# A change to a kernel

A Trainium2 kernel in Tile. Each change is traced through the code before it is run; then its result is given, and at the end why.

## The inputs

From the reference program:

~~~python
D_MODEL = 1024
BATCH = 1
SEQ = 512
DEPTH = 2
N_A_LAYERS = max(1, DEPTH // 2)
N_B_LAYERS = DEPTH - N_A_LAYERS
SSM_GROUP = 16
SSM_GROUPS = D_MODEL // SSM_GROUP
SSM_STATE = 64
STEP_MIN = 1e-3
STEP_MAX = 1e-1
N_HEADS = 16
QK_NOPE_DIM = 64
QK_ROPE_DIM = 32
QK_DIM = QK_NOPE_DIM + QK_ROPE_DIM
V_DIM = 64
Q_LORA_RANK = 384
KV_LORA_RANK = 256
ROPE_THETA = 10000.0
Q_BLOCK = 128
D_FF = -(-8 * D_MODEL // (3 * 256)) * 256
EPS = 1e-6
NEG_INF = -1e30
HEAD_DIM = 64
D_MIX = D_MODEL
HA = (D_MIX // 2) // (2 * HEAD_DIM)
HB = (D_MIX // 4) // HEAD_DIM
HC = (D_MIX // 4) // HEAD_DIM
WA = HA * 2 * HEAD_DIM
WB = HB * HEAD_DIM
WC = HC * HEAD_DIM
ROT_DIM = HEAD_DIM // 4
ROPE_THETA_2 = 500000.0
LN_EPS = 1e-5
SUBLN_EPS = 1e-5
DEEPNORM_ALPHA = (2 * DEPTH) ** 0.25
DEEPNORM_BETA = (8 * DEPTH) ** -0.25
SPLIT_SIZES = (WA, WA, WA, WA, WB, WB, WB, HB, WB, WC, WC, WC, WC)
VALUE_SEGMENTS = (2, 6, 11)
D_IN = sum(SPLIT_SIZES)
_drawn_inputs = setup_inputs
def setup_inputs(seed=0):
    out = dict(first_inputs(seed))
    for name, value in second_inputs(seed + 1).items():
        if name != "x":
            out[name + "_2"] = value
    return out
def setup_inputs(seed=0):
    import zlib
    import numpy as np
    out = dict(_drawn_inputs(seed))
    spreads = {}
    factors = {'mix_norm': 5.955,
     'ffn_norm': 2.876,
     'ssm_lambda_re': 8.0,
     'ssm_b_re': 3.227,
     'ssm_b_im': 3.226,
     'ssm_c_re': 3.194,
     'ssm_c_im': 3.221,
     'kv_in_norm': 8.0,
     'mla_kv_a_norm': 8.0,
     'mla_k_nope_norm': 8.0,
     'mla_k_rope_norm': 8.0,
     'mla_q_a_norm': 8.0,
     'mla_q_nope_norm': 8.0,
     'mla_q_rope_norm': 8.0,
     'ln_in_g_2': 2.726,
     'b_forget_2': 52.044,
     'lambda_q1_2': 2.934,
     'lambda_k1_2': 2.923,
     'lambda_q2_2': 8.0,
     'lambda_k2_2': 2.732,
     'subln_g_2': 8.0}
    for name, (base, spread) in spreads.items():
        noise = np.random.default_rng([zlib.crc32(name.encode()), seed]).standard_normal(out[name].shape)
        drawn = base * np.exp(spread * noise) if base else spread * noise
        out[name] = jnp.asarray(drawn.astype(out[name].dtype))
    for name, factor in factors.items():
        out[name] = (out[name] * factor).astype(out[name].dtype)
    return out
~~~

## The kernel

This version passes the check below. Parts that the changes do not touch are left out, as marked.

~~~python
import math
import re
from collections import deque
from contextlib import ExitStack
from itertools import chain, cycle
import numpy as np
import concourse.bass as bass
import concourse.tile as tile
from concourse import mybir
F32 = mybir.dt.float32
F32R = mybir.dt.float32r
BF16 = mybir.dt.bfloat16
# ... lines 13 to 16 left out
P = 128
D = 1024
S = 512
NB = S // P
# ... lines 21 to 24 left out
NCH = S // T8
# ... lines 26 to 34 left out
TWO_PI_2 = float(np.float32(np.round((2 * math.pi - 6.28125) * 2.0**21) / 2.0**21))
# ... lines 36 to 38 left out
_COLS = {}
def _col_layout():
    at = 0
# ... lines 42 to 46 left out
    ):
        _COLS[name] = (at, n)
        at += n
    return at
NCOL = _col_layout()
_ROWS = {}
def _row_layout():
    at = 0
    for name, n in (("g_qr", 32), ("g_kr", 32), ("bf0", 4), ("bf1", 4)):
        _ROWS[name] = (at, n)
        at += n
    return at
NROW = _row_layout()
class Plan:
# ... lines 61 to 65 left out
    EVERY_TABLE = (AF.Copy, AF.Identity, AF.Square)
# ... lines 67 to 85 left out
        self.first, self.urgent, self.before = set(), False, 0.0
    def switch(self, close, open):
# ... lines 88 to 99 left out
        self.ops.append((self.NONE, 0.0, 0.0, deps, self.clock, fn, 0.0, 0.0, None))
# ... lines 101 to 109 left out
    def region(ap):
# ... lines 111 to 118 left out
        row = math.prod(t.shape[1:]) * 4 // b
        p, lo = divmod(ap.offset, row)
        hi = lo
        for step, n in pat[1:]:
            lo += min(0, step * (n - 1))
            hi += max(0, step * (n - 1))
        return t.name, p, p + pat[0][1], lo * b, (hi + 1) * b
    def cost(self, eng, name, a, k, out, ins):
        n = max(math.prod(v.shape[1:]) for v in [out] + ins)
        if eng == self.PE:
            m, n = a[1], math.prod(out.shape[1:])
            if name == "transpose":
                t = n * 2 / 2400.0
            elif m.dtype == F32R:
                t = max(n, 256) / 2400.0
            else:
                t = n / 2400.0 * (1 if m.dtype == BF16 else 4)
                if k.get("tile_position") and k["tile_position"][1]:
                    t = 0.016
            return (t + 0.003,) * 2
        if eng == self.DVE:
            t = 0.068 + n / 960.0 + (0.012 if k.get("accum_out") is not None else 0)
            if name in ("tensor_scalar", "scalar_tensor_tensor") and any(v.shape[1:] == (1,) for v in ins):
                t += 0.06
            if name == "tensor_scalar" and out.space != bass.MemoryType.PSUM and n > 64 and all(v.space != bass.MemoryType.PSUM for v in ins):
                t = 0.12 + n / 1920.0
            return t, t
        if eng == self.ACT:
            t = (0.05 if any(v.space == bass.MemoryType.PSUM for v in ins) else 0.10) + n * 0.00083
            t += 0.08 if any(v.shape[1:] == (1,) for v in ins) else 0
            t += 0.10 if k.get("accum_out") is not None else 0
            return t, t
        if eng == self.POOL:
            if a[-1] is ALU.pow:
                t = 0.3 + n * 0.165
            elif name == "memset":
                t = 0.04 + n * 0.0008
            elif name == "affine_select":
                t = 0.05 + n * 0.0015
            else:
                t = 0.15 + n * 0.0021
            return t, t
        by = math.prod(out.shape) * 4
        return 0.45, by / 360e3 * (2 if min(self.run(out), self.run(ins[0])) < 128 else 1)
    @staticmethod
    def run(ap):
        n = 1
        for step, m in reversed(ap.dims[1:] if isinstance(ap, View) else ap.ap):
# ... lines 167 to 170 left out
    def add(self, eng, name, f, a, k, table=None):
        isap = lambda v: isinstance(v, (View, bass.AP))
        outs = [v for v in list(a[:1]) + [k.get("accum_out")] if isap(v)]
        ins = [v for v in list(a[1:]) + [v for x, v in k.items() if x != "accum_out"] if isap(v)]
# ... lines 175 to 179 left out
        on_chip = lambda v: isinstance(v, View) or type(v.tensor).__name__ == "Tile"
        reads = [self.region(v) for v in ins if on_chip(v)]
        writes = [self.region(v) for v in outs if on_chip(v)]
        if table is not None:
            if table != self.table or name != "activation":
                self.table = table
                writes.append(("table", 0, 1, 0, 1))
            else:
                reads.append(("table", 0, 1, 0, 1))
# ... lines 189 to 202 left out
        for g in {v.slot.group for v in ins + outs if isinstance(v, View)}:
            lag.update((d, 0.3) for d in g.gate)
            g.used.append(i)
        for r in reads:
            self.mem[r[0]][1].append((r, i))
# ... lines 208 to 211 left out
        hold, done = self.cost(eng, name, a, k, outs[0] if outs else None, ins) if outs else (1.3, 1.3)
        real = lambda v: v.real() if isinstance(v, View) else v
        load, rows, idle = 0.0, 0.0, None
        if eng == self.PE:
            rows = a[1].shape[0] / P
            if name == "matmul" and k["start"] and self.filler is not None:
                idle = self.fillers(a[0], {o for r in writes for o in back[r]})
            load = a[1].shape[-1] / 1200.0 * (0.25 if a[1].dtype == BF16 else 1)
        self.ops.append((eng, hold, done, lag, self.clock,
# ... lines 221 to 226 left out
    def fillers(self, out, deps):
        if len(out.shape) != 2 or out.offset >= math.prod(out.tensor.shape[1:]):
            return None
        z, n, mm = self.filler, min(P, out.shape[1]), self.tensor.real.matmul
        deps = deps | {o for _, o in self.mem[self.region(z)[0]][0]}
        return deps, lambda: mm(out[:, :n], z[:, : out.shape[0]], z[:, :n], start=True, stop=True)
    def emit(self):
        order = self.schedule()
        for i in order:
            n, j = self.fills.get(i, (0, i))
            for _ in range(n):
# ... lines 238 to 240 left out
    def schedule(self):
        ops, N = self.ops, len(self.ops)
        succ = [[] for _ in range(N)]
        for i, o in enumerate(ops):
            for d, lag in o[3].items():
                succ[d].append((i, lag))
        due = [0.0] * N
        for i in range(N - 1, -1, -1):
            eng, hold, done = ops[i][:3]
            due[i] = min((due[s] - done - lag for s, lag in succ[i]), default=1e9)
            if eng == self.PE or not succ[i]:
                due[i] = min(due[i], ops[i][4])
        best = None
        for _ in range(self.ROUNDS):
# ... lines 255 to 267 stand in the diff
            if not left[i]:
                ready[ops[i][0]].append(i)
        order, end, before = [], [0.0] * N, 0.0
        self.fills, recent, work = {}, deque(), 0.0
        wait, places = [len(o[8][0]) if o[8] else 0 for o in ops], {}
        frees = [[] for _ in range(N)]
        for i, o in enumerate(ops):
            for d in o[8][0] if o[8] else ():
                frees[d].append(i)
        while len(order) < N:
            t, e = min((max(free[e], min(at[i] for i in ready[e])), e) for e in range(6) if ready[e])
            if e == self.PE:
                i = min((i for i in ready[e] if at[i] <= t + 1e-9),
                        key=lambda i: (due[i] + self.SWITCH * max(0.0, ops[i][6] - before), i))
                t, before = max(t, free[e] + ops[i][6] - before), ops[i][1]
                while recent and recent[0][0] < t - self.TICK:
                    work -= recent.popleft()[1]
                if t - free[e] > self.FILL + 0.15 and places:
                    j = min(places, key=places.get)
                    back = max(free[e], places[j])
                    n = min(int((t - back - 0.1) / self.FILL), math.ceil((self.FLOOR * self.TICK - work) / self.FILL))
                    if n > 0:
                        self.fills[i] = n, j
# ... lines 291 to 296 stand in the diff
            else:
                i = min((i for i in ready[e] if at[i] <= t + 1e-9), key=lambda i: (due[i], i))
            ready[e].remove(i)
            hold, done = ops[i][1:3]
            if e == self.PE:
                hold, done = hold * rate, done * rate
            free[e], end[i] = t + hold, t + done
            if e == self.SP:
                end[i] = dma = max(t + 1.1, dma) + done
            order.append(i)
            for j in frees[i]:
                wait[j] -= 1
                if not wait[j]:
                    places[j] = end[i] + 0.25
            for s, lag in succ[i]:
                left[s] -= 1
                at[s] = max(at[s], end[i] + lag)
                if not left[s]:
                    ready[ops[s][0]].append(s)
        return order, end
    def backward(self, end, succ):
        ops, N, T = self.ops, len(self.ops), max(end)
        left = [len(s) for s in succ]
        free, at, ready, dma = [0.0] * 6, [0.0] * N, [[] for _ in range(6)], 0.0
        for i in range(N):
            if not left[i]:
                ready[ops[i][0]].append(i)
        start, n = [0.0] * N, 0
        tail = [at[i] + o[2] - o[1] for i, o in enumerate(ops)]
        while n < N:
            t, e = min((max(free[e], min(tail[i] for i in ready[e])), e) for e in range(6) if ready[e])
            i = max((i for i in ready[e] if tail[i] <= t + 1e-9), key=lambda i: (end[i], i))
# ... lines 329 to 331 left out
            if e == self.SP:
                dma = max(at[i], dma) + done
# ... lines 334 to 336 left out
            for d, lag in ops[i][3].items():
                left[d] -= 1
                at[d] = max(at[d], back + lag)
                tail[d] = at[d] + ops[d][2] - ops[d][1]
                if not left[d]:
                    ready[ops[d][0]].append(d)
        return start
class Group:
    def __init__(self, plan, name):
        self.plan, self.name, self.slots, self.used, self.gate = plan, name, [], [], []
    def make(self, shape, dtype, name):
        n = math.prod(shape[1:])
        slot = Slot(self, f"{self.name}_{len(self.slots)}", n, dtype)
        self.slots.append(slot)
        return View(slot, [(n, P), (1, n)], 0, dtype, ()).shaped(shape)
# ... lines 352 to 360 left out
        self.group, self.name, self.n, self.dtype = group, name, n, dtype
class View:
    space = bass.MemoryType.SB
    def __init__(self, slot, dims, offset, dtype, path):
        self.slot, self.dims, self.offset, self.dtype, self.path = slot, dims, offset, dtype, path
        self.shape = tuple(n for _, n in dims)
# ... lines 367 to 380 left out
    def __getitem__(self, key):
        keys = key if isinstance(key, tuple) else (key,)
        dims, off = [], self.offset
        for x, (step, n) in zip(keys, self.dims):
# ... lines 385 to 390 left out
            dims.append((step * s, m))
        return self.step(dims + self.dims[len(keys) :], off, "__getitem__", key)
    def bitcast(self, dtype):
        v = self.step(self.dims, self.offset, "bitcast", dtype)
        v.dtype = dtype
        return v
    def unsqueeze(self, axis):
        return self.step(self.dims[:axis] + [(0, 1)] + self.dims[axis:], self.offset, "unsqueeze", axis)
    def to_broadcast(self, shape):
        return self.step([(s if n == m else 0, m) for (s, n), m in zip(self.dims, shape)], self.offset, "to_broadcast", shape)
    def rearrange(self, pattern, **sizes):
        left, right = ([g.strip("() ").split() for g in re.findall(r"\([^)]*\)|\S+", side)] for side in pattern.split("->"))
        dims = {}
        for names, (step, n) in zip(left, self.dims):
            known = math.prod(sizes.get(x, 1) for x in names)
            for x in reversed(names):
                m = sizes.get(x, n // known)
                dims[x] = (step, m)
                step *= m
        out = [(dims[g[-1]][0], math.prod(dims[x][1] for x in g)) for g in right]
        return self.step(out, self.offset, "rearrange", pattern, **sizes)
    def shaped(self, shape):
        v = self[: shape[0], : math.prod(shape[1:])]
        if len(shape) > 2:
            names = [f"a{i}" for i in range(len(shape) - 1)]
            v = v.rearrange(f"p ({' '.join(names)}) -> p {' '.join(names)}", **dict(zip(names[1:], shape[2:])))
        return v
class Rings:
    def __init__(self, make):
        self.make, self.rings = make, {}
    def tile(self, shape, dtype, name=None, tag=None, bufs=1):
        if tag is None:
            return self.make(shape, dtype, name)
        r = self.rings.setdefault(tag, [0, []])
        k = r[0] % bufs
        r[0] += 1
        n = math.prod(shape[1:])
        if k == len(r[1]):
            r[1].append(self.make([P, n], dtype, f"{tag}_r{k}"))
        t = r[1][k]
        assert t.dtype == dtype, tag
        return t.shaped(shape) if isinstance(t, View) else t[: shape[0], :n]
class Choice:
    def __init__(self, a, b, tags):
        self.a, self.b, self.tags = a, b, tags
    def tile(self, shape, dtype, name=None, tag=None, bufs=1):
        return (self.b if tag in self.tags else self.a).tile(shape, dtype, name, tag, bufs)
class Net:
    def __init__(self, ctx, tc, A, out, dbg=None, stop=None):
# ... lines 440 to 446 left out
        E = ctx.enter_context
# ... lines 448 to 450 left out
        ps = E(tc.tile_pool(name="ps", bufs=1, space=bass.MemoryType.PSUM))
        self.bank = [ps.tile([P, 512], F32, name=f"bank{i}") for i in range(8)]
    def fixed(self, name):
        pool = self.ctx.enter_context(self.tc.tile_pool(name=name, bufs=1))
        return Rings(lambda shape, dtype, name: pool.tile(shape, dtype, name=self.n(name)))
    def n(self, s):
        self.uid += 1
        return f"{s}_{self.uid}"
# ... lines 459 to 465 left out
    def col(self, name, j=0):
        at, _ = _COLS[name]
        return self.cols[:, at + j : at + j + 1]
    def colv(self, name):
        at, n = _COLS[name]
        return self.cols[:, at : at + n]
    def row(self, name, a=0, b=None):
        at, n = _ROWS[name]
        return self.rows[:, at + a : at + (n if b is None else b)]
    def dump(self, name, tiles):
        if name in self.dbg:
            d = self.dbg[name]
            for j, t in enumerate(tiles):
# ... lines 479 to 490 left out
    def warm(self, z):
        self.nc.vector.memset(z, 0.0)
        p = self.psum("o")
        for _ in range(5):
            self.nc.tensor.matmul(p[:, :256], z[:, :P], z[:, :256], start=True, stop=True)
    def load_x(self):
        nc = self.nc
        self.x = []
        for j in range(KC):
            t = self.xp.tile([P, S], F32, name=f"x{j}")
            nc.sync.dma_start(t, self.A["xT"][j])
            self.x.append(t)
# ... lines 503 to 513 left out
    def wconv(self, raw, ncol, gain=None, cuts=1):
# ... lines 515 to 517 left out
        if gain is not None:
            k = gain.shape[-1]
# ... lines 520 to 523 left out
        for c in range(0, ncol, w):
            p = slice(c, c + w)
            nc.scalar.activation(hi[:, p], raw[:, p], AF.Copy)
            nc.vector.tensor_tensor(lo[:, p], raw[:, p], hi[:, p], ALU.subtract)
        return hi, lo
    def split_gain(self, src, hi, lo, g):
        nc = self.nc
        if g is None:
            nc.scalar.activation(hi, src, AF.Copy)
            nc.vector.tensor_tensor(lo, src, hi, ALU.subtract)
        else:
            nc.scalar.activation(hi, src, AF.Copy, scale=g)
            nc.vector.scalar_tensor_tensor(lo, src, g, hi, ALU.mult, ALU.subtract)
    def hilo(self):
        if self.ring is not None:
# ... lines 539 to 550 left out
    def fm_gen(self, wd, mt, xs, evac, gain=None, order=None, w=None):
# ... lines 552 to 555 left out
        for a, k in enumerate(order):
            while callable(xs[k]) and xs[k]() is None:
# ... lines 558 to 563 left out
    def gemm_fm(self, wd, mt, xs, gain=None):
        got = []
        for _ in self.fm_gen(wd, mt, xs, got.append, gain):
            pass
        return got[0]
    def gemm_half(self, wd, mt, xs, h):
# ... lines 570 to 574 left out
        for k, (xh, xl) in enumerate(xs):
# ... lines 576 to 578 left out
    def fm_halves(self, wd, mts, xs):
        ws = [self.wsplit(wd[mt], KC * P) for mt in mts]
        ps = [self.psum("g") for _ in mts]
        for t in HALF:
            for (hi, lo), p in zip(ws, ps):
                for k, (xh, xl) in enumerate(xs):
                    c = slice(k * P, (k + 1) * P)
                    self.mm3(p[:, t], hi[:, c], lo[:, c], xh[:, t], xl[:, t], k == 0, k == KC - 1)
            yield ps
    def later(self, ticks, fn):
        self.deferred.append([ticks, fn])
    def tick(self):
# ... lines 591 to 594 left out
        for _, fn in due:
            fn()
    def flush(self, fill=()):
        for _ in fill:
# ... lines 599 to 601 left out
    def run_steps(self, steps):
        for fn, fill, n in steps:
            fn()
            for _ in range(n):
# ... lines 606 to 608 left out
    def drain(gens):
        for g in gens:
            for _ in g:
                pass
    @staticmethod
    def weave(steps, gens, units):
# ... lines 615 to 618 left out
        for i, st in enumerate(steps):
# ... lines 620 to 624 left out
        for _ in f:
            pass
    def stat_add(self, key, src, j, square=True, eng=None, buf=None):
# ... lines 628 to 637 left out
        if square:
            q = self.xp.tile([P, S], F32, name=self.n("sq"), tag="sq", bufs=1) if buf is None else buf
# ... lines 640 to 648 left out
    def rsqrt(self, out, ms):
        nc, n = self.nc, ms.shape[-1]
# ... lines 651 to 653 left out
        V = nc.vector
        t = self.small(4 if n <= 4 else 16, "nw")[:, :n]
        nc.scalar.activation(out, ms, AF.Ln)
        nc.scalar.activation(out, out, AF.Exp, scale=-0.5)
# ... lines 658 to 665 left out
    def bcast(self, pool, c, bufs=2):
# ... lines 667 to 683 left out
        V = nc.vector
# ... lines 685 to 698 left out
    def v_sincos(self, pool, x, w, keep=None):
# ... lines 700 to 702 left out
        V = nc.vector
# ... lines 704 to 720 left out
        cs = (keep or pool).tile([P, w], F32, name=self.n("vcos"))
# ... lines 722 to 733 left out
    def s5_params(self, pool, prm):
        nc, A = self.nc, self.A
        V, G = nc.vector, nc.gpsimd
# ... lines 737 to 743 left out
        sn, cs = self.v_sincos(pool, th, w)
# ... lines 745 to 841 left out
        V = self.nc.vector
# ... lines 843 to 860 left out
        pp = pool.tile([P, 4, 2, P], F32, name=self.n("P"), tag="s5P", bufs=1)
# ... lines 862 to 905 left out
    def s5_x(self, pool, m, us, pt):
        nc, V, G = self.nc, self.nc.vector, self.nc.gpsimd
# ... lines 908 to 915 left out
        cs, sn = (tab[:, :, a : a + 1].to_broadcast([P, 4, 2, NCH]) for a in range(2))
# ... lines 917 to 966 left out
    def layer0_mix(self, pool):
        nc, tc, A = self.nc, self.tc, self.A
        V, G = nc.vector, nc.gpsimd
# ... lines 970 to 997 left out
        for tag, bufs in (("s5Q", 3),) * 3 + (("s5PT", 2),):
# ... lines 999 to 1017 left out
        self.drain(self.s5_table(pool, i, G) for i in range(2))
# ... lines 1019 to 1124 left out
    def ffn(self, fp, wgu, wdn, xg, after=None, norm=None, nxt=None):
# ... lines 1126 to 1177 left out
    def rope_first(self, pool, keep):
# ... lines 1179 to 1188 left out
        sn, cs = self.v_sincos(pool, ang, NB * 16, keep)
# ... lines 1190 to 1223 left out
    def layer1_mix(self, mh, xs):
        tc, A = self.tc, self.A
        nc = self.nc
        V, G, SC = nc.vector, nc.gpsimd, nc.scalar
# ... lines 1228 to 1231 left out
        vt = mh.tile([P, NB, 3, 256], F32, name="vt")
# ... lines 1233 to 1243 left out
        def load_group(g):
            wkv[g] = self.wsplit(A["w_kvb"][g], 1024)
            for at, n in ((0, 768), (768, 384)):
# ... lines 1247 to 1249 left out
                V.tensor_tensor(l, raw[:, :n], h, ALU.subtract)
        def inv_root(E, y, s):
            n = y.shape[-1]
            if E is G:
# ... lines 1254 to 1264 left out
        def kv_part(g, b, E, bank="g"):
# ... lines 1266 to 1272 left out
            SC.activation(kn, pk[:, 0:256], AF.Copy)
            SC.activation(vt[:, b, g % 3], pk[:, 256:512], AF.Copy, scale=skv[:, b : b + 1])
            SC.activation(sqk, kn, AF.Square, scale=skv[:, b : b + 1])
# ... lines 1276 to 1282 left out
            for e in range(2):
                r = slice(64 * e, 64 * e + 64)
                SC.activation(kt[e][r, slot, t], tp[r, 0:256].rearrange("p (j t) -> p j t", j=2), AF.Copy)
        def q_part(g, b, E):
# ... lines 1287 to 1293 left out
            SC.activation(qr, pq[:, 0:384], AF.Copy)
            SC.activation(sqq, qr, AF.Square, scale=sq[:, b : b + 1])
# ... lines 1296 to 1308 left out
            E.tensor_tensor(d3(ro, 32)[:, :, 0:16], d3(rc, 32)[:, :, 0:16], d3(rs, 32)[:, :, 16:32], ALU.subtract)
# ... lines 1310 to 1317 left out
            SC.activation(qt[0][0:96, slot, t], tp[0:96, 0:256].rearrange("p (j t) -> p j t", j=2),
                          AF.Copy, scale=gq[0:96, 0:1])
# ... lines 1320 to 1334 left out
        for a, f in enumerate((rcos, rsin)):
            for h in range(2):
                V.scalar_tensor_tensor(
                    qcs[:, :, a, 16 * h : 16 * h + 16], f, 1.0 / math.sqrt(96),
                    self.row("g_qr", 16 * h, 16 * h + 16).unsqueeze(1).to_broadcast([P, NB, 16]),
                    ALU.mult, ALU.mult)
        def latent(key, ps, gname, cs):
            for m, p in enumerate(ps):
# ... lines 1343 to 1345 left out
                cs.append((hi, lo))
        def latent_scale(key, nt):
            ps = self.psum("o")
            self.colsum(ps, key)
            m1, m2, s2 = (mh.tile([P, NB], F32, name=self.n(key)) for _ in range(3))
            V.tensor_tensor(m1, ps[:, 0:NB], s1q, ALU.mult)
# ... lines 1352 to 1356 left out
        *_, rp = self.thin(mh, A["w_kr"], 32, self.colv("g_kvin"))
# ... lines 1358 to 1362 left out
        ssk, rk = self.small(), self.small()
# ... lines 1364 to 1366 left out
        self.rsqrt(rk, ssk)
        V.tensor_tensor(kr, kr, rk.unsqueeze(2).to_broadcast([P, NB, 32]), ALU.mult)
        V.tensor_tensor(kr, kr, self.row("g_kr").unsqueeze(1).to_broadcast([P, NB, 32]), ALU.mult)
# ... lines 1370 to 1373 left out
        V.tensor_tensor(kr[:, :, 0:16], kr2[:, :, 0:16], kr3[:, :, 16:32], ALU.subtract)
# ... lines 1375 to 1381 left out
        pq.append(qa(2))
# ... lines 1383 to 1387 left out
        SC.activation(krt[0:32], tp[0:32], AF.Copy)
# ... lines 1389 to 1393 left out
        for at, n in ((0, 768), (768, 384)):
            raw = self.wload(A["w_qb"][0][:, at : at + n], n)
            h, l = (w.rearrange("p a b -> p (a b)")[:, at : at + n] for w in qw[0])
            SC.activation(h, raw[:, :n], AF.Copy)
            V.tensor_tensor(l, raw[:, :n], h, ALU.subtract)
# ... lines 1399 to 1402 left out
        def attend(t):
# ... lines 1404 to 1406 left out
            ps = [self.psum("s") for _ in range(2)]
            for e in range(2):
                r = slice(0, 96) if e == 0 else slice(0, P)
                mm(ps[e][:, :n], qt[e][r, slot, i * P : n], kt[e][r, slot, :n], start=True, stop=True)
            sm = self.small(2, "es")
            e2 = [tk() for _ in range(2)]
            for e in range(2):
                self.softmax_exp(e2[e], ps[e], i, sm[:, e : e + 1])
# ... lines 1415 to 1418 left out
            for e in range(2):
# ... lines 1420 to 1425 left out
                else:
                    SC.activation(o[:, :n], tp[:, :n], AF.Copy)
                pt.append(o)
# ... lines 1429 to 1431 left out
            for j in range(i + 1):
                for e in range(2):
                    h = (2 * pr + e) % 4
                    mm(po[64 * e : 64 * e + 64, i * P : (i + 1) * P],
                       vt[:, j, pr // 2 % 3, h * 64 : h * 64 + 64], pt[e][:, j * P : (j + 1) * P],
# ... lines 1437 to 1455 left out
        self.dump("o1", [h for h, _ in os])
# ... lines 1457 to 1480 left out
    def ln_half(self, pool, h, g, b, hs=None, out=None):
        nc, V, G = self.nc, self.nc.vector, self.nc.gpsimd
# ... lines 1483 to 1486 left out
        for a, (j, src) in enumerate(pairs):
# ... lines 1488 to 1494 left out
        V.tensor_tensor(v, v, m2, ALU.subtract)
        self.rsqrt(c[:, 0:2], v)
        V.tensor_tensor(c[:, 2:4], mu, c[:, 0:2], ALU.mult)
        if h and out is not None:
            nc.behind(self.stored)
        yield
        p = [self.psum("s") for _ in range(2)]
# ... lines 1502 to 1504 left out
        nc.scalar.activation(bc, p[1][:, :256], AF.Copy)
        for m in range(KC):
# ... lines 1507 to 1509 left out
            (G if m in (GS, GT)[h] else V).tensor_tensor(x, x, bc, ALU.subtract)
            bias, gain = self.col(b, m), self.col(g, m)
            if out is not None:
                nc.scalar.activation(x, x, AF.Identity, bias=bias, scale=gain)
# ... lines 1514 to 1517 left out
            nc.scalar.activation(hi, x, AF.Identity, bias=bias, scale=gain)
            (G if m in (GA, GB)[h] else V).tensor_scalar(x, x, gain, bias, ALU.mult, ALU.add)
            V.tensor_tensor(lo, x, hi, ALU.subtract)
    def halves(self, add, order, pool, g, b, hs=None, out=None, nxt=None):
        norm, start = [], None
        for h in range(2):
            for a, m in enumerate((range(KC), order)[h]):
# ... lines 1525 to 1531 left out
        for _ in range(2):
# ... lines 1533 to 1538 left out
    def lambdas(self, bp):
        nc, V = self.nc, self.nc.vector
        lam = bp.tile([P, 2], F32, name="lam")
        sub = bp.tile([P, 2], F32, name="subg")
        lv = bp.tile([P, 2, 2, 2, 64], F32, tag="tk", bufs=7)
        nc.sync.dma_start(lv.rearrange("p a b l d -> p (a b l d)"), self.A["lamv"])
        pr = bp.tile([P, S], F32, tag="tk", bufs=7)[:, :256].rearrange("p (a d) -> p a d", d=64)
# ... lines 1546 to 1548 left out
        e = self.v_exp(bp, sm, 4)
        V.tensor_tensor(lam, e[:, 0:2], e[:, 2:4], ALU.subtract)
        self.nlam, self.sub = [], []
        for l in range(2):
# ... lines 1553 to 1555 left out
            self.nlam.append(lam[:, l : l + 1])
            self.sub.append(sub[:, l : l + 1])
    def block2_layer(self, bp, l, hs, start):
        nc, A = self.nc, self.A
        V, G, SC = nc.vector, nc.gpsimd, nc.scalar
        wf, wv = A[f"w_in2f{l}"], A[f"w_in2v{l}"]
        tk = lambda: bp.tile([P, S], F32, tag="tk", bufs=7)
        rk = lambda: bp.tile([P, S], F32, tag="rk", bufs=3)
        own = lambda dt: bp.tile([P, S], dt, tag="qk", bufs=16)
# ... lines 1565 to 1567 left out
        qk = lambda: (own, shared)[l](F32R)
        self.ring = (None, own)[l]
        vt = [bp.tile([P, NB, 256], F32, tag=f"vt{i}") for i in range(4)]
        tile_ix = {"aq": 0, "ak": 4, "bq": 8, "bk": 10, "cq": 12, "ck": 14, "ag": 16, "bg": 20, "cg": 22}
        fm = lambda name, j: self.gemm_fm(wf, tile_ix[name] + j, hs)
        def vblock(blk):
# ... lines 1574 to 1577 left out
            for b in range(NB):
                self.drain([self.tm_gen(pcs, hs, b, 256, lambda p, b=b: SC.activation(
                    vt[blk][:, b], p[:, :256], AF.Copy))])
                yield
        halves = (slice(0, 64), slice(64, P))
        def split_q(src, sc):
            t = [qk(), qk()]
            for e, r in enumerate(halves):
                SC.activation(t[e][r], src[r], AF.Copy, scale=sc)
                V.scalar_tensor_tensor(t[e][halves[1 - e]], src[r], sc, t[e][r], ALU.mult, ALU.subtract)
            return t
        def split_k(src, E):
            t, low = [qk(), qk()], qk()
            for e, r in enumerate(halves):
                for to in (r, halves[1 - e]):
                    SC.activation(t[e][to], src[r], AF.Copy)
                E.tensor_tensor(low[r], src[r], t[e][r], ALU.subtract)
            return t + [low]
        def scores2(q, k, e, i):
            n, d, r = (i + 1) * P, slice(i * P, (i + 1) * P), halves[e]
# ... lines 1598 to 1601 left out
        def roped(name, j, sc):
            p = fm(name, j)
            x, sw = rk(), rk()
            SC.activation(x, p, AF.Copy, scale=sc)
# ... lines 1606 to 1610 left out
        def gate(dst, p):
            g = bp.tile([P, S], F32, tag="gt", bufs=8)
            SC.activation(g, p, AF.Silu)
            dst.append(g)
# ... lines 1615 to 1620 left out
        ga, gb, gc = [], [], []
        qa, ka, qc, kc, qb, kb = ({} for _ in range(6))
        self.banks(g=(0, 1, 2, 3), s=(4, 5), t=(6,), o=(7,))
        for p in next(start):
            gate(ga, p)
        gate(ga, fm("ag", 3))
        for j in range(2):
            gate(gb, fm("bg", j))
# ... lines 1629 to 1635 stand in the diff
        V.tensor_tensor(z3(zf), bfp[:, 0:128].rearrange("p (b h) -> p b h", h=32)[:, :, 0:4],
                        self.row(f"bf{l}").unsqueeze(1).to_broadcast([P, NB, 4]), ALU.add)
        V.scalar_tensor_tensor(nz, zf, -1.0, zf, ALU.mult, ALU.min)
        SC.activation(nz, nz, AF.Exp)
        SC.activation(nz, nz, AF.Ln, bias=1.0)
        V.tensor_scalar(zf, zf, 0.0, None, ALU.min)
        V.tensor_tensor(lf, zf, nz, ALU.subtract)
        qc[0] = split_q(fm("cq", 0), 0.125)
        kc[0] = split_k(fm("ck", 0), V)
        cp = self.psum("g")
# ... lines 1646 to 1652 stand in the diff
        def values(pr, i, pts, blk):
            if i == 0:
                outs[pr] = self.psum("o")
            po = outs[pr]
            for j in range(i + 1):
                for e in range(2):
                    at = (2 * pr + e) * 64
                    nc.tensor.matmul(po[64 * e : 64 * e + 64, i * P : (i + 1) * P], vt[blk][:, j, at : at + 64],
                                     pts[e][:, j * P : (j + 1) * P], start=j == 0, stop=j == i,
                                     tile_position=(0, 64 * e))
            return outs.pop(pr) if i == NB - 1 else None
        def attend_c(pr, i):
            n, d = (i + 1) * P, slice(i * P, (i + 1) * P)
            pts = []
            for e in range(2):
                p = scores2(qc[pr], kc[pr], e, i)
                z, sp = tk(), tk()
                SC.activation(z[:, :n], p[:, :n], AF.Copy)
                V.tensor_scalar(sp[:, :n], z[:, :n], 30.0, None, ALU.min)
                SC.activation(sp[:, :n], sp[:, :n], AF.Exp)
                SC.activation(sp[:, :n], sp[:, :n], AF.Ln, bias=1.0)
# ... lines 1674 to 1678 left out
                G.tensor_tensor(z[:, :n], z[:, :n], sp[:, :n], ALU.subtract)
                SC.activation(z[:, :n], z[:, :n], AF.Exp)
                G.affine_select(z[:, d], z[:, d], pattern=[[-1, P]], compare_op=ALU.is_gt, fill=0.0, base=0,
                                channel_multiplier=1)
                pts.append(self.transp(bp, z, i, e))
            po = values(pr, i, pts, 3)
            if po is not None:
                V.tensor_tensor(gc[pr], po, gc[pr], ALU.mult)
        sums = {}
        def attend_a(h, i):
# ... lines 1689 to 1692 left out
            ps = [scores2(qa[h], ka[h], e, i) for e in range(2)]
            e1, e2 = (self.softmax_exp(tk(), ps[e], i, sums[h][e][:, i : i + 1]) for e in range(2))
# ... lines 1695 to 1699 left out
            pt, po = self.transp(bp, e1, i, i % 2), outs[h]
            for j in range(i + 1):
                nc.tensor.matmul(po[:, i * P : (i + 1) * P], pt[:, j * P : (j + 1) * P],
                                 vt[h // 2][:, j, h % 2 * P : (h % 2 + 1) * P], start=j == 0, stop=j == i)
            if i < NB - 1:
                return
            on, sq = rk(), rk()
            ss, rs = self.small(), self.small()
            SC.activation(on, outs.pop(h), AF.Copy)
            SC.activation(sq, on, AF.Square)
# ... lines 1710 to 1712 left out
            V.tensor_tensor(r1q, r1, r1, ALU.mult)
            V.tensor_tensor(ss, ss, r1q, ALU.mult)
            V.tensor_scalar(ss, ss, 1.0 / P, LN_EPS, ALU.mult, ALU.add)
            self.rsqrt(rs, ss)
            V.tensor_tensor(rs, rs, r1, ALU.mult)
            o3 = on.rearrange("p (b d) -> p b d", d=P)
            V.tensor_tensor(o3, o3, rs.unsqueeze(2).to_broadcast([P, NB, P]), ALU.mult)
            tp = self.psum("t")
# ... lines 1721 to 1749 stand in the diff
                V.reciprocal(sm, sm)
                V.tensor_scalar(w[:, :n], w[:, :n], sm, None, ALU.mult)
                pts.append(self.transp(bp, w, i, e))
            po = values(pr, i, pts, 2)
            if po is not None:
                V.tensor_tensor(gb[pr], po, gb[pr], ALU.mult)
        vs = [vblock(i) for i in range(3)]
        def half_v(i):
            next(vs[i])
            next(vs[i])
        def cq1():
            qc[1] = split_q(fm("cq", 1), 0.125)
        def ck1():
            kc[1] = split_k(fm("ck", 1), V)
        def aq(h):
            qa[h] = split_q(roped("aq", h, 0.125), 1.0)
# ... lines 1766 to 1783 stand in the diff
        units += [(attend_b, pr, i) for pr in range(2) for i in range(NB)]
        for t, (fn, pr, i) in enumerate(units):
            for b in before.get(t, ()):
                b()
            fn(pr, i)
        for pr in range(2):
            split_y(6 + pr, gb[pr])
        self.banks(g=(0, 1, 2, 3), s=(4, 5), t=(6,), o=(7,))
# ... lines 1792 to 1794 left out
        self.ring = (own, None)[l]
        nxt = [self.hilo() for _ in range(KC)] if l == 0 else None
        def add(m, h):
            if m >= 2:
                x, p = self.x[m][:, HALF[h]], self.gemm_half(wo, m, ys, h)
            elif h == 0:
# ... lines 1801 to 1804 left out
        return self.halves(add, (0, 1, 5, 6, 7, 2, 3, 4), bp, f"ln_g{l}", f"ln_b{l}", hs=nxt, out=self.out if l else None,
                           nxt=None if l else (A["w_in2f1"], range(16, 19)))
    def block2(self, bp, hs):
        nc, tc, A = self.nc, self.tc, self.A
        self.cos2 = bp.tile([P, S], F32, name="cos2")
        self.sin2 = bp.tile([P, S], F32, name="sin2")
        nc.sync.dma_start(self.cos2, A["cos2"])
        nc.sync.dma_start(self.sin2, A["sin2"])
        self.lambdas(bp)
        self.load_mask(bp)
        for l in range(2):
            hs = self.block2_layer(bp, l, *hs)
    def build(self):
# ... lines 1818 to 1827 left out
        def after0(m):
            self.stat_add("n", self.x[m], m)
            xs.append(self.xs_split(m, None))
# ... lines 1831 to 1845 left out
        self.block2(Choice(bl, bh, (None, "qk", "gt")), hs)
        self.nc.switch(["bl", "bh"], [])
        self.nc.emit()
def _fm(w):
    k, m = w.shape
    return np.ascontiguousarray(
        w.reshape(k // P, P, m // P, P).transpose(2, 1, 0, 3).reshape(m // P, P, k))
def _tm(w, n):
    k, m = w.shape
# ... lines 1855 to 1860 left out
def _layout(i):
# ... lines 1862 to 1911 left out
    qb = i["mla_w_q_b"][0].reshape(384, 4, 4, 96)
    qb = np.concatenate([qb[..., :64].reshape(384, 4, 256), qb[..., 64:].reshape(384, 4, 128)], axis=2)
    a["w_qb"] = _tm(qb.reshape(384, 1536), 384)
    a["w_o"] = _fm(i["mla_w_o"][0])
    names = ("aq", "ak", "av", "ag", "bq", "bk", "bv", "bf", "bg", "cq", "ck", "cv", "cg")
    sizes = (512, 512, 512, 512, 256, 256, 256, 4, 256, 256, 256, 256, 256)
    ends = np.cumsum(sizes)
    for l in range(2):
        w = {nm: i["w_in_2"][l][:, e - n : e] for nm, n, e in zip(names, sizes, ends)}
        a[f"w_in2f{l}"] = _fm(np.concatenate([w[n] for n in ("aq", "ak", "bq", "bk", "cq", "ck", "ag", "bg", "cg")], axis=1))
# ... lines 1922 to 1930 left out
    cs, sn = np.ones((64, S), f), np.zeros((64, S), f)
    cs[0:8] = cs[8:16] = np.cos(ang)
    sn[0:8], sn[8:16] = -np.sin(ang), np.sin(ang)
    a["cos2"], a["sin2"] = np.concatenate([cs, cs]), np.concatenate([sn, sn])
# ... lines 1935 to 1938 left out
def _body(tc, A, out, dbg=None, stop=None):
    with ExitStack() as ctx:
        E = mybir.EngineType
        ctx.enter_context(tc.manual_schedule(engines={E.PE, E.DVE, E.Activation, E.Pool, E.SP}))
        Net(ctx, tc, A, out, dbg, stop).build()
def kernel(**inputs):
# ... lines 1945 to 1948 left out
    args = {n: nc.dram_tensor(n, a.shape, mybir.dt.from_np(a.dtype), kind="ExternalInput").ap()
# ... lines 1950 to 1955 left out
~~~

## The check

Each version is built for the chip and then run in the instruction-level simulator with its race detector on. The run must end, and the outputs must be finite and agree with the reference within bounds. A version can fail by a data race, a semaphore race, a deadlock, NaN or inf, wrong values, a read of memory that it has not written, or a refusal by the build. The simulator fills memory that was never written with NaN and refuses most reads of bytes that still belong to an earlier tile. Tile gives a tile its slot at its first write; tiles of one tag take their slots in the order in which the code first writes them, while other ready work may be reordered; a deadlock over slots is found when the kernel is built.

## Change 1, to the kernel above

~~~diff
--- before.py
+++ after.py
@@ -255,13 +255,16 @@
             for i in self.first:
                 due[i] = i - N
             order, end = self.forward(due, succ)
+            print('%.1f'%max(end),self.cold)
             if best is None or max(end) < best[0]:
                 best = max(end), order, end, self.fills
             due = self.backward(end, succ)
         self.end, self.fills = best[2:]
+        print('fills',sum(n for n,_ in self.fills.values()),len(self.fills))
         return best[1]
     def forward(self, due, succ):
         ops, N = self.ops, len(self.ops)
+        self.cold=[]
         left = [len(o[3]) for o in ops]
         free, at, ready, dma = [0.0] * 6, [0.0] * N, [[] for _ in range(6)], 0.0
         for i in range(N):
@@ -291,6 +294,7 @@
                         recent.append((t, n * self.FILL))
                         work += recent[-1][1]
                 rate = 1.0 if work >= self.DUTY * self.TICK else 2.0
+                if rate>1 and (not self.cold or t-self.cold[-1]>3): self.cold.append(round(t))
                 recent.append((t, ops[i][1] * ops[i][7]))
                 work += recent[-1][1]
                 places.pop(i, None)
@@ -1629,7 +1633,7 @@
         for j in range(2):
             gate(gc, fm("cg", j))
         self.load_exp()
-        cn = bp.tile([P, S], F32, tag="cn", bufs=1)
+        cn = rk()
         *_, bfp = self.thin(bp, A[f"w_bf{l}"], 4)
         zf, lf, nz = (self.small(16) for _ in range(3))
         z3 = lambda v: v.rearrange("p (b h) -> p b h", h=4)
@@ -1646,7 +1650,11 @@
         for b in range(NB):
             nc.tensor.transpose(cp[0:4, b * P : (b + 1) * P], lf[:, b * 4 : b * 4 + 4], self.ident)
         V.tensor_tensor_scan(cn[0:4], self.ones[0:4].to_broadcast([4, S]), cp[0:4], 0.0, ALU.mult, ALU.add)
-        V.tensor_scalar(cn[32:36], cn[0:4], -1.0, None, ALU.mult)
+        cs = bp.tile([P, S], F32R, tag="cn", bufs=1)
+        SC.activation(cs[0:4], cn[0:4], AF.Copy)
+        V.tensor_tensor(cs[32:36], cn[0:4], cs[0:4], ALU.subtract)
+        for a in (0, 32):
+            G.tensor_scalar(cs[64 + a : 68 + a], cs[a : a + 4], -1.0, None, ALU.mult)
         self.drain([vblock(3)])
         self.banks(g=(0, 1), s=(2, 3, 4), t=(5, 6), o=(7,))
         outs = {}
@@ -1721,29 +1729,34 @@
             for b in range(NB):
                 nc.tensor.transpose(tp[:, b * P : (b + 1) * P], on[:, b * P : (b + 1) * P], self.ident)
             V.scalar_tensor_tensor(ga[h], tp, self.sub[l], ga[h], ALU.mult, ALU.mult)
-        def forgetting(p, dst, tiles, j, sc):
-            for e in range(2):
-                t, h = tiles[e], 2 * j + e
-                if e == 0:
-                    SC.activation(t[0:64], p[0:64], AF.Copy, scale=sc)
-                else:
-                    V.tensor_scalar(t[0:64], p[64:P], sc, None, ALU.mult)
-                G.memset(t[64:96], 1.0)
-                if dst is qb:
-                    nc.sync.dma_start(t[65:66], cn[h : h + 1])
-                else:
-                    nc.sync.dma_start(t[64:65], cn[32 + h : 33 + h])
-                dst[h] = t
-        def pieces(v):
-            v = v.rearrange("p b c -> p (b c)")
-            return v[:, 0:S], v[:, S : 2 * S]
+        def extra(t, h, own, row):
+            G.memset(t[64:96].bitcast(F32), 1.0)
+            for a in range(2):
+                nc.sync.dma_start(t[own + a : own + a + 1], cs[row + 32 * a + h : row + 32 * a + h + 1])
+            return t
+        def forget_q(j):
+            p = fm("bq", j)
+            t = split_q(p, 0.125)
+            for e, r in enumerate(halves):
+                low = extra(qk(), 2 * j + e, 64, 0)
+                SC.activation(low[0:64], p[r], AF.Copy, scale=0.125)
+                qb[2 * j + e] = t[e], low
+        def forget_k(j):
+            p = fm("bk", j)
+            for e, r in enumerate(halves):
+                t, low = qk(), extra(qk(), 2 * j + e, 66, 64)
+                for to in halves:
+                    SC.activation(t[to], p[r], AF.Copy)
+                V.tensor_tensor(low[0:64], p[r], t[r], ALU.subtract)
+                kb[2 * j + e] = t, low
         def attend_b(pr, i):
             n = (i + 1) * P
             pts, ps = [], []
             for e in range(2):
                 h = 2 * pr + e
                 ps.append(self.psum("s"))
-                nc.tensor.matmul(ps[e][:, :n], qb[h][0:66, i * P : n], kb[h][0:66, :n], start=True, stop=True)
+                for a, r in enumerate((P, 68)):
+                    nc.tensor.matmul(ps[e][:, :n], qb[h][a][0:r, i * P : n], kb[h][a][0:r, :n], start=a == 0, stop=a == 1)
             for e in range(2):
                 sm = self.small(1)
                 w = self.softmax_exp(tk(), ps[e], i, sm)
@@ -1766,18 +1779,17 @@
         def ak(h):
             ka[h] = split_k(roped("ak", h, 1.0), G)
         def bk1():
-            p = fm("bk", 1)
             for j in range(2):
                 split_y(j, gc[j])
-            forgetting(p, kb, gc, 1, 1.0)
+            forget_k(1)
             for h in range(4):
                 split_y(2 + h, ga[h])
         before = {0: [cq1], 1: [ck1], 2: [lambda: aq(0)], 3: [lambda: ak(0)], 4: [lambda: half_v(0)],
                   5: [lambda: half_v(0)], 6: [lambda: aq(1)], 7: [lambda: ak(1)], 9: [lambda: aq(2)],
                   10: [lambda: ak(2)], 12: [lambda: half_v(1)], 13: [lambda: half_v(1)], 14: [lambda: aq(3)],
-                  15: [lambda: ak(3)], 17: [lambda: forgetting(fm("bq", 0), qb, pieces(vt[3]), 0, 0.125)],
-                  18: [lambda: forgetting(fm("bk", 0), kb, pieces(vt[0]), 0, 1.0)], 20: [lambda: half_v(2)],
-                  22: [lambda: half_v(2)], 24: [lambda: forgetting(fm("bq", 1), qb, pieces(vt[1]), 1, 0.125)],
+                  15: [lambda: ak(3)], 17: [lambda: forget_q(0)],
+                  20: [lambda: half_v(2), lambda: forget_k(0)],
+                  22: [lambda: half_v(2)], 24: [lambda: forget_q(1)],
                   25: [bk1]}
         units = [(attend_c, pr, i) for pr in range(2) for i in range(NB)]
         units += [(attend_a, h, i) for h in range(4) for i in range(NB)]
~~~

### Trace

1. The hunks, in order.
- `schedule`: two `print` calls, reading `self.cold` and `self.fills`.
- `forward`: sets `self.cold=[]` and appends to it. Host only.
- `cn` moves from tag "cn" to the "rk" ring (3 buffers, F32).
- The negation into `cn[32:36]` goes. A new F32R tile `cs` (tag "cn", bufs 1) gets rows 0:4 from ScalarE, 32:36 from VectorE, 64:68 and 96:100 from GpSimd.
- `forgetting` and `pieces` give way to `extra`, `forget_q`, `forget_k`. These use `qk()` tiles (F32R), memsets through an F32 view, and sync DMAs out of `cs`.
- `attend_b`: two accumulating matmuls, of 128 and 68 rows, into one "s" bank.
- `bk1` and `before`: new calls; `forget_k(0)` moves from unit 18 to unit 20.

2. Host lines. `self.forward` runs before the first `print`, so `self.cold` exists. The values of `self.fills` are pairs `n, j`, which unpack. Neither line touches the schedule.

3. Does `cn` survive in the "rk" ring? It is taken before `thin`, written by the scan, and read by the two ops that fill `cs`. Between these points the printed code calls `split_q(fm("cq", 0))` and `split_k`, which take only `qk()`. The next printed `rk()` is in `roped` at unit 2, after the last read of `cn` in program order. `Plan.add` records reads and writes per region. The body of `thin` is left out; three `rk()` calls there would be needed to wrap. The dtype assert holds, F32 on both sides.

4. Contents of `cs`. Rows 0:4 hold hi(c), rows 32:36 hold c − hi, rows 64:68 hold −hi, rows 96:100 hold −lo. All start on a multiple of 32. `V.tensor_tensor(cs[32:36], cn[0:4], cs[0:4], ...)` has both inputs in quadrant 0. The GpSimd loop runs a=0 (0:4 to 64:68) and a=32 (32:36 to 96:100), SBUF only, and neither op reads the other's output. These GpSimd ops shift partitions by 64 and read F32R. The Trainium skill, "GPSIMD Engine Reference", states that core k owns 16 partitions for ordinary compute; whether the build accepts this shift, the Trainium skill does not say. This stays an open risk of refusal.

5. DMA rows in `extra`. For q, own=64, row=0: `t[64]` gets `cs[h]`, `t[65]` gets `cs[32+h]`; rows 66, 67 stay 1. For k, own=66, row=64: `t[66]` gets `cs[64+h]`, `t[67]` gets `cs[96+h]`; rows 64, 65 stay 1. With h=3 the last source row is 99, which step 4 wrote. The memset of 64:96 overlaps the DMA rows, so the region record orders them. The dot product over rows 64:68 is hi_q + lo_q − hi_k − lo_k. The old code had k row 64 = −c_k against q row 64 = 1, and q row 65 = c_q against k row 65 = 1, the same c_q − c_k.

6. DMA dtype. Source `cs` is F32R and destination `low` is F32R, issued on `nc.sync`. The Trainium skill, "DMA: Bandwidth & Descriptors", states that a cast during DMA is possible only from GpSimd, that a float32r source is read as float32, and that a float32r destination therefore always casts. The equal dtypes on both sides do not avoid this. `extra` bitcasts only the memset operand; `t[own + a : own + a + 1]` in the `dma_start` keeps F32R. The same page says this restriction is enforced at build time. The old DMAs wrote F32 tiles (`vt` pieces and `gc`). The first such call is `forget_q(0)` of layer 0, e=0, a=0, and it is illegal on the sync queue.

7. Score arithmetic. `split_q` gives `t[0]` = [hi; lo] and `t[1]` = [lo; hi] over the halves. In `forget_k`, `t` holds k_hi in both halves, so the 128-row matmul gives (q_hi + q_lo)·k_hi. The second matmul uses q `low[0:64]` = rounded 0.125·q and k `low[0:64]` = k − k_hi, giving q_hi·k_lo plus the bias of step 5. For e=1, `V.tensor_tensor(low[0:64], p[r], t[r])` has one PSUM input and one SBUF input, both from partition 64. All 68 rows read are written. `start` is set on a=0 alone, on the same columns; at i=3, n=512 fills one bank. The values agree with the old form.

8. The "qk" ring of 16 in layer 0, counted from the printed calls. `qc0` takes slots 0–1, `kc0` 2–4, `qc1` 5–6, `kc1` 7–9, `aq0` 10–11, `ak0` 12–14, `aq1` 15 and 0 at unit 6 (`qc0` ended at unit 3), `ak1` 1–3 at unit 7, `aq2` 4–5 at unit 9, `ak2` 6–8, `aq3` 9–10 at unit 14 (`aq0` ended at 11), `ak3` 11–13. `forget_q(0)` at unit 17 takes 14, 15, 0, 1; head 1 ended at unit 15. `forget_k(0)` at unit 20 takes 2–5; `aq2` in 4–5 ended at unit 19, which explains the move. `forget_q(1)` at unit 24 takes 6–9, with head 3 ended at 23. `forget_k(1)` at unit 25 takes 10–13. Pair 0 in 14–5 lives until unit 27 and is not reached by these. The start offset shifts all slots alike.

9. The `split_y` calls and layer 1. `split_y` and `shared` are left out. In layer 1 `self.ring` is `own`, and the ring behind `shared` cannot be counted from the printed lines. No judgement rests on them.

10. PSUM in `bk1`. `fm("bk", 1)` now runs after the `split_y` of `gc`, inside `forget_k`. The bank `p` is read by ScalarE and VectorE, as in `split_q`; each VectorE read follows the ScalarE write of `t[r]`, and Tile serialises two engines on one bank. Space is unchanged apart from `cs` replacing `cn` at 2 KiB per partition; the F32R tiles come from existing rings.

11. Weighing. The arithmetic, the rows read and the layer 0 ring close. Step 6 shows a DMA on the sync queue into an F32R destination, which counts as a cast and is allowed only from GpSimd; it is met on every schedule, while the kernel is emitted, before any simulation. The GpSimd partition shift of step 4 is a second possible refusal of the same class. A ring overrun in layer 1 would surface only later. The forecast is a refusal by the build.

Verdict before the run: the build refuses it (chance of passing: 17 in 100).

### Result

The version was refused by the build.

~~~text
ValueError: only gpsimd can initiate dmas that cast (dtypes that differ, or float32r to float32r), but attempted to cast in_=AP(tensor=Tile(name='bl_14_8866', shape=VecI64([128, 512]), dtype=dt.float32r, base_partition=0, manual_sbuf_range=None, manual_base_name=None, donated_from=None), offset=0, ap=[[512, 1], [1, 512]], const_val=None, runtime_checks=(), dep_tracking_offset=None) to out=AP(tensor=Tile(name='bh_14_6180', shape=VecI64([128, 512]), dtype=dt.float32r, base_partition=0, manual_sbuf_range=None, manual_base_name=None, donated_from=None), offset=32768, ap=[[512, 1], [1, 512]], const_val=None, runtime_checks=(), dep_tracking_offset=None)
  line 1955, in _body: Net(ctx, tc, A, out, dbg, stop).build()
  line 1860, in build: self.nc.emit()
  line 239, in emit: self.ops[i][5]()
  line 221, in <lambda>: lambda: f(*[real(v) for v in a], **{x: real(v) for x, v in k.items()}), load, rows, idle))
~~~

## Trying a fix

Step 6 found this fault: `in_` at offset 0 is row 0 of `cs`, and `out` at offset 32768 = 64 * 512 is `t[64]`, both float32r. The repair must show both sides of `extra`'s `dma_start` as F32, which keeps the bits and the sync queue.

~~~diff
--- before.py
+++ after.py
@@ -1733,5 +1733,6 @@
             G.memset(t[64:96].bitcast(F32), 1.0)
             for a in range(2):
-                nc.sync.dma_start(t[own + a : own + a + 1], cs[row + 32 * a + h : row + 32 * a + h + 1])
+                nc.sync.dma_start(t[own + a : own + a + 1].bitcast(F32),
+                                  cs[row + 32 * a + h : row + 32 * a + h + 1].bitcast(F32))
             return t
         def forget_q(j):
~~~

Equal F32 views on both sides make a plain copy. The bits in `cs` were already rounded on writing, and `bitcast` keeps slot, offset and dims, so the recorded regions and order stay. The memset in `extra` already uses such a view. What remains is what the refusal may have hidden: the GpSimd shift by 64 partitions, the "qk" slots of layer 1 and the left-out `split_y`. A pass is likely. Chance of passing: 80 in 100.

The patched version passed the check.

The run confirms that F32 views on both sides of the `dma_start` in `extra` cure the refusal; the patched version was not run on a chip. The copies stay on the sync queue, and no part of the change or overlap is given up. The same run passed the GpSimd shift that the forecast feared, but a pass does not confirm each slot count for "qk". By the printed message dtypes that differ cast too, so on the sync queue the F32 view on the destination alone would still be refused. A version with only that view was not run. The printed code shows no second float32r DMA to mend.

## Why change 1 failed

The Trainium skill, "DMA: Bandwidth & Descriptors", gives the deciding rule: a float32r source is read as float32, so a float32r destination always casts, and only GpSimd may start such a DMA. Before the change the row copies ran on the same queue from the F32 `cn` into F32 `vt` pieces and `gc` tiles, so nothing cast.

On a chip. The build refuses this version, so no program exists and nothing reaches a chip.

The trace in hindsight. Step 6 decided it, with the right rule and the right call. Step 4's doubt is settled for this check: the patched version keeps the GpSimd negation shifted by 64 partitions, and it passed. The Q7 cores are counted from the operand's start partition, so core 0 serves both the four rows read and the four written. Step 8 assumed that `roped` and `split_y` take nothing from the "qk" ring in layer 0, while steps 3 and 9 left `thin` and `shared` open; the pass shows no failure there, but does not confirm the counts.

To carry over. When a change retypes a tile to float32r, check every `dma_start` that writes it: from any engine but GpSimd a float32r destination is refused as a cast even when the source is float32r too. Viewing both operands as F32 makes it a plain copy.
